# A change to a kernel

A Trainium2 kernel in Tile for eight cores. Each change is traced through the code before it is run; then its result is given, and at the end why.

## The inputs

From the reference program:

~~~python
D_MODEL = 1024
BATCH = 1
SEQ = 512
DEPTH = 2
GRID_W = 64
CTX_LEN = 256
N_MIXERS = 2
N_HEADS = 16
HEAD_DIM = D_MODEL // N_HEADS
NA_KH = 8
NA_KW = 16
SWA_KV_HEADS = 4
SWA_GROUP = N_HEADS // SWA_KV_HEADS
SWA_WINDOW = 128
SWA_BLOCK = 128
D_FF = 4 * D_MODEL
ROPE_BASE = 10000.0
NORM_EPS = 1e-6
NEG_INF = -1e30
N_NA_LAYERS = (DEPTH + 1) // 2
N_SWA_LAYERS = DEPTH // 2
kernel_name = "hybrid_natten_swa_prefix_dit"
_drawn_inputs = setup_float32
def setup_float32(seed: int = 0) -> dict:
    key = jax.random.key(0)
    ks = jax.random.split(key, 24)
    f = jnp.float32
    d = D_MODEL
    kv_w = SWA_KV_HEADS * HEAD_DIM
    def nrm(k, shape, scale):
        return jax.random.normal(k, shape, f) * scale
    return {
        "x": nrm(ks[0], (BATCH, SEQ, d), 1.0),
        "c": nrm(ks[1], (BATCH, d), 1.0),
        "ctx": nrm(ks[2], (BATCH, CTX_LEN, d), 1.0),
        "c_ctx": nrm(ks[3], (d,), 1.0),
        "ada_w": nrm(ks[4], (DEPTH, d, 6 * d), 0.5 * d ** -0.5),
        "ada_b": nrm(ks[5], (DEPTH, 6 * d), 0.02),
        "g_mix": 1.0 + nrm(ks[6], (DEPTH, d), 0.02),
        "g_mlp": 1.0 + nrm(ks[7], (DEPTH, d), 0.02),
        "mlp_w1": nrm(ks[8], (DEPTH, d, D_FF), d ** -0.5),
        "mlp_w2": nrm(ks[9], (DEPTH, D_FF, d), D_FF ** -0.5),
        "na_wqkv": nrm(ks[10], (N_NA_LAYERS, d, 3 * d), d ** -0.5),
        "na_q_gain": 1.0 + nrm(ks[11], (N_NA_LAYERS, HEAD_DIM), 0.02),
        "na_k_gain": 1.0 + nrm(ks[12], (N_NA_LAYERS, HEAD_DIM), 0.02),
        "na_rpb": nrm(ks[13], (N_NA_LAYERS, N_HEADS, 2 * NA_KH - 1, 2 * NA_KW - 1), 0.1),
        "na_wo": nrm(ks[14], (N_NA_LAYERS, d, d), d ** -0.5),
        "swa_wqkv": nrm(ks[15], (N_SWA_LAYERS, d, d + 2 * kv_w), d ** -0.5),
        "swa_q_gain": 1.0 + nrm(ks[16], (N_SWA_LAYERS, HEAD_DIM), 0.02),
        "swa_k_gain": 1.0 + nrm(ks[17], (N_SWA_LAYERS, HEAD_DIM), 0.02),
        "swa_sink": nrm(ks[18], (N_SWA_LAYERS, N_HEADS), 0.5),
        "swa_wo": nrm(ks[19], (N_SWA_LAYERS, d, d), d ** -0.5),
    }
def setup_float32(seed=0):
    import zlib
    import numpy as np
    out = dict(_drawn_inputs(seed))
    spreads = {}
    factors = {'g_mix': 8.0,
     'g_mlp': 4.422,
     'na_q_gain': 8.0,
     'na_k_gain': 8.0,
     'na_rpb': 8.0,
     'swa_q_gain': 8.0,
     'swa_k_gain': 8.0,
     'swa_sink': 8.0}
    for name, (base, spread) in spreads.items():
        noise = np.random.default_rng([zlib.crc32(name.encode()), seed]).standard_normal(out[name].shape)
        drawn = base * np.exp(spread * noise) if base else spread * noise
        out[name] = __import__('jax').numpy.asarray(drawn.astype(out[name].dtype))
    for name, factor in factors.items():
        out[name] = (out[name] * factor).astype(out[name].dtype)
    return out
def setup_inputs():
    return {k: jnp.asarray(v).astype(jnp.bfloat16) for k, v in setup_float32(0).items()}
~~~

## The kernel

This version passes the check below. Parts that the changes do not touch are left out, as marked.

~~~python
import numpy as np
import ml_dtypes
from concourse import mybir
import concourse.bass as bass
BF = mybir.dt.bfloat16
F32 = mybir.dt.float32
FR = mybir.dt.float32r
I32 = mybir.dt.int32
AF = mybir.ActivationFunctionType
ALU = mybir.AluOpType
AX = mybir.AxisListType
G8 = [list(range(8))]
ALL = ("core_a", "core_b", "hbm")
EPS = 1e-6
NEG = -1e30
MAGIC = 1597463007
def input_shard_spec():
    return {
        "c": (None, ALL),
        "c_ctx": (ALL,),
        "ada_w": (None, ALL, None),
        "na_rpb": (None, ALL, None, None),
        "na_wo": (None, None, ALL),
        "swa_wo": (None, None, ALL),
        "swa_sink": (None, ALL),
        "mlp_w1": (None, None, ALL),
        "mlp_w2": (None, ALL, None),
    }
# ... lines 29 to 56 left out
def kernel(tc, ins, outs):
    nc = tc.nc
    V, S, P, T = nc.vector, nc.scalar, nc.gpsimd, nc.tensor
# ... lines 60 to 65 left out
    with ExitStack() as es:
        ET = mybir.EngineType
# ... lines 68 to 73 left out
        def sb(shape, dt, name=None):
            cnt[0] += 1
            return pool.tile(shape, dt, name=name or f"t{cnt[0]}")
        def wk(shape, dt, tag, bufs=2):
            cnt[0] += 1
            return work.tile(shape, dt, name=f"w{cnt[0]}", tag=tag, bufs=bufs)
        def tg(shape, dt, tag):
            cnt[0] += 1
            return pool.tile(shape, dt, name=f"g{cnt[0]}", tag=tag)
        def ps(shape, dt=F32):
            cnt[0] += 1
            return psp.tile(shape, dt, name=f"p{cnt[0]}", tag="ps")
        def psS(dt=F32):
            cnt[0] += 1
            return pss.tile([128, 1024], dt, name=f"s{cnt[0]}", tag="S")
        narrow = [False]
        held = [None]
        def aux():
            return ps([128, 512]) if narrow[0] else psS()
        def after(inst, dep):
            tc.add_manual_dep(inst.ins, dep.ins.name, mybir.DependencyInfo(
                mybir.DependencyClass.Sync, mybir.DependencyReason.DATA), reason="load order")
        def bcast(dst, src, pat, stream, kind="repeat"):
            with tc.collective(replica_groups=G8, shared_outs=[dst], sems=1, stream=stream) as cc:
                (recv,) = cc.sems
                inc = cc.remote_dma_broadcast_einops(dst, src, remote_sem=recv, **{kind: pat})
                return cc.wait_inc(recv, inc, acquire=[dst])
        AGP = "R p f -> S p R f"
# ... lines 102 to 126 left out
        def wq_load(m):
            return nc.sync.dma_start(out=wq0[:, :, m * 128:m * 128 + 128],
                                     in_=ins["na_wqkv"][0].rearrange("(k p) f -> p k f", p=128)[:, :, bass.ds(pid * 128 + m * 1024, 128)])
# ... lines 130 to 160 left out
        X = sb([128, 2, 272], BF, "X")
# ... lines 162 to 174 left out
        def chained(inst, depth=2):
            after(inst, chain[-depth])
            chain.append(inst)
# ... lines 178 to 180 left out
        def load_layer(i):
            depth = 2 - i
            wo[i] = sb([128, 8, 128], BF)
            w1[i] = sb([128, 8, 512], BF) if i == 0 else tg([128, 8, 512], BF, "whi0")
            w2[i] = sb([128, 4, 1024], BF) if i == 0 else tg([128, 4, 1024], BF, "whi1")
            chained(nc.sync.dma_start(out=wo[i][:], in_=ins["na_wo" if i == 0 else "swa_wo"][0].rearrange("(k p) f -> p k f", p=128)), depth)
            w1v = ins["mlp_w1"][i].rearrange("(k p) f -> p k f", p=128)
            w2v = ins["mlp_w2"][i].rearrange("(k p) f -> p k f", p=128)
            for q in range(2):
                chained(nc.sync.dma_start(out=w1[i][:, q * 4:q * 4 + 4, :], in_=w1v[:, q * 4:q * 4 + 4, :]), depth)
            for q in range(2):
                chained(nc.sync.dma_start(out=w2[i][:, q * 2:q * 2 + 2, :], in_=w2v[:, q * 2:q * 2 + 2, :]), depth)
# ... lines 193 to 195 left out
        def x_in(c, key, t0, g, ev):
            pt = psS(BF)
            for e in range(2):
                for j in range(2):
                    T.transpose(pt[:, e * 256 + j * 128:e * 256 + j * 128 + 128], xt[c][:, j, (g * 2 + e) * 128:(g * 2 + e) * 128 + 128], idb)
            dst = uG[key][:, g * 2:g * 2 + 2, t0 * 128:t0 * 128 + 256]
            src = pt[:, 0:512].rearrange("p (e t) -> p e t", e=2)
            if ev is V:
                V.tensor_copy(dst, src)
            else:
                S.copy(dst, src)
        def x_sq(c, key, t0):
            for j in range(2):
                sq = wk([128, 1024], BF, "sq", 1)
                S.activation(sq[:], xt[c][:, j, :], AF.Square, accum_out=ms0[key][:, t0 + j:t0 + j + 1])
        SQ = {}
        def ssq_send(c):
            pq = aux()[:, 0:2]
            for j in range(2):
                T.matmul(pq[:, j:j + 1], SQ[c][:, j * 128:j * 128 + 128], onesc[:], start=True, stop=True)
            def post():
                own_ = sb([128, 2], F32)
                V.tensor_copy(own_[:], pq)
                allq = sb([128, 8, 2], F32)
                bcast(allq[:], own_[:], AGP, "q" + c)
                QQ[c] = allq
            return post
# ... lines 223 to 235 left out
        def stats_b(st, keep=0):
            nt = st["nt"]
            pr = aux()
            for j in range(nt):
                T.matmul(pr[0:2, j * 128:j * 128 + 128], st["st2"][:, j, :], idb, start=True, stop=True)
            for _ in range(keep):
                T.matmul(pr[:, 512:768], idb, big[:, 0:256], start=True, stop=True)
            rows = sb([2, nt * 128], BF)
            st["rows"] = rows
            return lambda: S.copy(rows[:], pr[0:2, 0:nt * 128])
        def st_a(c):
            ms = sb([128, 2], F32)
            V.tensor_reduce(ms[:], QQ[c][:].rearrange("p r j -> p j r"), AX.X, ALU.add)
            ST[c] = stats_a(ms, 2, VV[c])
        def st_b(c, keep=0):
            return stats_b(ST[c], keep)
        QQ, ST = {}, {}
        VV = {"C": 1, "A": 0, "B": 0}
# ... lines 254 to 268 left out
        def brow_a(shG, w, width):
            nb = width // 128
            pb = aux()
            for m in range(nb):
                for k in range(8):
                    T.matmul(pb[:, m * 2:m * 2 + 2], w[:, k, m * 128:m * 128 + 128], shG[:, k, :], start=(k == 0), stop=(k == 7))
            col = sb([128, 2 * nb], BF)
            return (col, nb), lambda: V.tensor_copy(col[:], pb[:, 0:2 * nb])
        def brow_b(cn):
            col, nb = cn
            pb = aux()
            for m in range(nb):
                T.matmul(pb[0:2, m * 128:m * 128 + 128], col[:, m * 2:m * 2 + 2], idb, start=True, stop=True)
            r = sb([2, nb * 128], BF)
            return r, lambda: S.copy(r[:], pb[0:2, 0:nb * 128])
        def do(f):
            p = f()
            if p:
                p()
        whi, wlo = {}, {}
        def fold(v):
            whi[v] = tg([128, 8, 384], BF, f"whi{v}")
            wlo[v] = tg([128, 8, 256], BF, f"wlo{v}")
            for k in range(8):
                if v == 1 and k % 2 == 0:
                    S.activation(whi[v][:, k, :], wq0[:, k, :], AF.Copy, scale=a0[:, k, v:v + 1])
                else:
                    V.tensor_scalar(whi[v][:, k, :], wq0[:, k, :], a0[:, k, v:v + 1], None, ALU.mult)
        def fold_lo(v):
            for k in range(8):
                V.scalar_tensor_tensor(wlo[v][:, k, :], wq0[:, k, 0:256], a0[:, k, v:v + 1], whi[v][:, k, 0:256], ALU.mult, ALU.subtract)
# ... lines 300 to 316 left out
        def own_mods2(layer, rec, js):
            vT = vBT[:]
            nm = len(js)
            md = sb([128, nm, 2], F32)
            V.tensor_reduce(md[:].rearrange("p m v -> p (m v)"), rec[:].rearrange("p r f -> p f r"), AX.X, ALU.add)
            V.tensor_tensor(md[:], md[:], vT[:, layer * 6 + js[0]:layer * 6 + js[-1] + 1].unsqueeze(2).to_broadcast([128, nm, 2]), ALU.add)
            for mi, j in enumerate(js):
                own[layer, j] = md[:, mi, :]
        def amul(layer, j, grow):
            a = sb([128, 2], F32)
            V.tensor_scalar(a[:], own[layer, j], 1.0, vBT[:, grow - 24:grow - 23], ALU.add, ALU.mult)
            return a
        def gather_sh(lst, stream):
            n = len(lst)
            s_ = sb([128, n, 2], F32)
            for i, (l, j) in enumerate(lst):
                V.tensor_copy(s_[:, i, :], own[l, j])
            g = sb([128, 8, n * 2], F32)
            bcast(g[:], s_[:].rearrange("p n v -> p (n v)"), AGP, stream)
            return g
        def gather_sh2(g, n):
            res = []
            for i in range(n):
                b = sb([128, 8, 2], BF)
                V.tensor_copy(b[:], g[:, :, i * 2:i * 2 + 2])
                res.append(b)
            return res
        gqk = sb([128, 1], F32, "gqk")
        vBT = sb([128, 18], F32, "vBT")
        def vec_t():
            vps = psS(BF)
            T.transpose(vps[:, 0:18], vec[:], idb[0:18, 0:18])
            V.tensor_copy(vBT[:], vps[:, 0:18])
            V.scalar_tensor_tensor(gqk[:], vBT[:, 16:17], 0.125, vBT[:, 17:18], ALU.mult, ALU.mult)
        def warm(n):
            w = held[0] or aux()
            for _ in range(n):
                T.matmul(w[:, 0:256], idb, big[:, 0:256], start=True, stop=True)
        QB = {}
# ... lines 356 to 360 left out
        def qkv0_hi(c, v, tiles, zs, ks):
            for k in ks:
                for z, j in zip(zs, tiles):
                    T.matmul(z[:], uG[c][:, k, j * 128:j * 128 + 128], whi[v][:, k, :], start=(k == 0), stop=False)
        def qkv0_lo(c, v, tiles, zs, ks):
            for k in ks:
                for z, j in zip(zs, tiles):
                    T.matmul(z[:, 0:256], uG[c][:, k, j * 128:j * 128 + 128], wlo[v][:, k, :], start=False, stop=False)
        def qkv0_b(c, zs, tiles):
            st = sx[c]
            for i, j in enumerate(tiles):
                T.matmul(zs[i][:], st["rows"][:, j * 128:j * 128 + 128], b0[:], start=False, stop=True)
        def qkv0_fin(c, zs, tiles, late=False):
# ... lines 374 to 385 left out
            def post():
                qns = []
                for i, j in enumerate(tiles):
                    qn = wk([128, 256], FR, "qn", 4)
                    qns.append(qn)
                    V.tensor_tensor(qn[:].rearrange("p (h d) -> p h d", h=4), zs[i][:, 0:256].rearrange("p (h d) -> p h d", h=4),
                                    rq[:, i * 4:i * 4 + 4].unsqueeze(2).to_broadcast([128, 4, 64]), ALU.mult)
                for i, j in enumerate(tiles):
                    S.activation(Vt[c, j][:], zs[i][:, 256:384], AF.Copy, scale=st["rstd"][:, j:j + 1])
                QB["q"] = qns
                return qns
            return post if late else post()
        def qkv0_tr(c, qns, tiles):
            pt = aux()
            for i, qn in enumerate(qns):
                T.matmul(pt[:, i * 128:i * 128 + 128], qn[:, 0:128], idr[:], start=True, stop=True)
                T.matmul(pt[:, 256 + i * 128:384 + i * 128], qn[:, 128:256], idr[:], start=True, stop=True)
            tok = slice(tiles[0] * 128, tiles[0] * 128 + 256)
            def post():
                S.activation(qT[c][:, tok], pt[:, 0:256], AF.Copy, scale=gqk[:])
                V.tensor_copy(kT[c][:, tok], pt[:, 256:512])
            return post
        ucnt = [0]
        class Unit:
            def __init__(self, smm, n, vts, po, hh, post, o=0):
                self.o = o
                self.smm, self.n, self.vts, self.po, self.hh, self.post = smm, n, vts, po, hh, post
                self.i = ucnt[0]
                ucnt[0] += 1
            def s(self):
                self.sp = psS()
                self.smm(self.sp)
            def mx(self):
                self.nm = wk([128, 1], F32, "nm", 4)
                V.reduce_max(self.nm[:], self.sp[:, self.o:self.o + self.n], AX.X, negate=True)
                self.pr = wk([128, 641], BF, "pr", 3)
                self.l = wk([128, 1], F32, "l", 4)
                S.activation(self.pr[:, 0:self.n], self.sp[:, self.o:self.o + self.n], AF.Exp, bias=self.nm[:], accum_out=self.l[:])
            def norm(self):
                w = len(self.vts) * 128
                V.reciprocal(self.l[:], self.l[:])
                self.pn = wk([128, 640], BF, "pn", 3)
                V.tensor_scalar(self.pn[:, 0:w], self.pr[:, 0:w], self.l[:], None, ALU.mult)
            def tr(self):
                w = len(self.vts) * 128
                tp = ps([128, w], BF)
                for t in range(len(self.vts)):
                    T.transpose(tp[:, t * 128:t * 128 + 128], self.pn[:, t * 128:t * 128 + 128], idb)
                self.PT = wk([128, 640], BF, "PT", 4)
                if self.i % 4:
                    S.copy(self.PT[:, 0:w], tp[:])
                else:
                    V.tensor_copy(self.PT[:, 0:w], tp[:])
            def pv(self):
                hh = self.hh
                if hh == 0:
                    self.po.append(ps([128, 128]))
                po = self.po[0]
                for t, vt in enumerate(self.vts):
                    T.matmul(po[hh * 64:hh * 64 + 64, :], vt, self.PT[:, t * 128:t * 128 + 128], start=(t == 0), stop=(t == len(self.vts) - 1))
# ... lines 446 to 475 left out
        def ag_o(c):
            oG[c] = tg([128, 8, 256], BF, "re" + c)
            bcast(oG[c][:], oT[c][:], AGP, c)
        def ev_o(c, b, last):
            def f(po):
                V.tensor_copy(oT[c][:, b * 128:b * 128 + 128], po[:])
                if last:
                    ag_o(c)
            return f
        def units_ctx():
            us = []
            for b in range(2):
                po = []
                for hh in range(2):
                    hs = slice(hh * 64, hh * 64 + 64)
                    def smm(sp, hs=hs, b=b):
                        T.matmul(sp[:, 0:256], qT["C"][hs, b * 128:b * 128 + 128], kT["C"][hs, :], start=True, stop=True)
                    us.append(Unit(smm, 256, [Vt["C", j][:, hs] for j in range(2)], po, hh, ev_o("C", b, b == 1) if hh else None))
            return us
# ... lines 495 to 502 left out
                    def smm(sp, hs=hs, b=b, hh=hh, w0=w0):
                        q = qT["L"][hs, b * 128:b * 128 + 128]
                        T.matmul(sp[:, 0:256], rev, Bt[:, hh, (0, 1, 1, 2)[b], :], start=True, stop=False)
                        T.matmul(sp[:, 0:256], q, kT["L"][hs, w0:w0 + 256], start=False, stop=True)
                        T.matmul(sp[:, 256:512], q, kT["C"][hs, :], start=True, stop=True)
# ... lines 508 to 541 left out
        HB = lambda ks: qkv0_hi("L", 0, (2, 3), zB, ks)
        LB = lambda ks: (lambda: qkv0_lo("L", 0, (2, 3), zB, ks))
# ... lines 544 to 551 left out
        def fin_b():
            qkv0_b("L", zB, (2, 3))
            return qkv0_fin("L", zB, (2, 3), True)
        def tr_b():
            do(lambda: qkv0_tr("L", QB["q"], (2, 3)))
            for i, s_ in enumerate((64, 192, 320)):
                a, b = s_ // 128, s_ // 128 + 1
                P.tensor_copy(Vs[i][0:64, :], Vt["L", a][64:128, :])
                P.tensor_copy(Vs[i][64:128, :], Vt["L", b][0:64, :])
        def mods_0():
            QB["rec"] = own_mods(0, adaw0, [2, 3, 4, 5], "m")
# ... lines 563 to 569 left out
        def mods0_a():
            own_mods2(0, QB["rec"], [2, 3, 4, 5])
            a_mlp0[0] = amul(0, 4, 38)
            g0[0] = gather_sh([(0, 3)], "m")
        def mods0_b():
            sh_m0[0] = gather_sh2(g0[0], 1)[0]
        hin = {"C": xTo["C"][:], "A": xTo["L"][:, 0:256], "B": xTo["L"][:, 256:512]}
        H, HID, PART, REC, T2 = {}, {}, {}, {}, {}
        def put_u(c, u):
            g = tg([128, 8, 256], BF, "ug" + c)
            bcast(g[:], u[:], AGP, c)
            uG[c] = g
        def put_sq(c, hn):
            SQ[c] = wk([128, 256], BF, "sqs", 2)
            S.activation(SQ[c][:], hn, AF.Square)
        def send_u(c, hn, a, v):
            u = tg([128, 256], BF, "us" + c)
            S.activation(u[:], hn, AF.Copy, scale=a[:, v:v + 1])
            put_u(c, u)
            put_sq(c, hn)
        GA = {}
# ... lines 591 to 600 left out
            def post():
                u = tg([128, 256], BF, "us" + c)
                V.scalar_tensor_tensor(u[:], py[:], GA[layer][:, v:v + 1], ha[:], ALU.mult, ALU.add)
                put_u(c, u)
                hn = sb([128, 256], FR if layer else F32)
                V.scalar_tensor_tensor(hn[:], py[:], own[layer, 2][:, v:v + 1], hin[c], ALU.mult, ALU.add)
                H[c] = hn
                put_sq(c, hn[:])
            return post
        PZ = {}
        def mlp1_k(c, layer, ms):
            for m in ms:
                if m % 2 == 0:
                    PZ[c] = ps([128, 512])
                pz = PZ[c, m] = PZ[c][:, m % 2 * 256:m % 2 * 256 + 256]
                ms_ = slice(m * 128, m * 128 + 128)
                for k in range(8):
                    T.matmul(pz, w1[layer][:, k, ms_], uG[c][:, k, :], start=(k == 0 and m % 2 == 0), stop=False)
        def mlp1_b(c, layer, brows, ms):
            if c not in HID or HID[c][1] != layer:
                HID[c] = (tg([128, 4, 256], BF, "hi" + c), layer)
            hid = HID[c][0]
            for m in ms:
                T.matmul(PZ[c, m], brows[:, m * 128:m * 128 + 128], ST[c]["rows"][:], start=False, stop=(m % 2 == 1))
            def post():
                for m in ms:
                    rl = wk([128, 256], F32, "rl", 3)
                    S.activation(rl[:], PZ[c, m], AF.Relu)
                    V.tensor_tensor(hid[:, m, :], rl[:], rl[:], ALU.mult)
            return post
        def mlp1(c, layer, brows, ms):
            mlp1_k(c, layer, ms)
            return mlp1_b(c, layer, brows, ms)
        def mlp2(c, layer, s2s):
            hid = HID[c][0]
# ... lines 636 to 649 left out
        def a2a(c, layer):
            rec = tg([128, 8, 256], BF, "re" + c)
            bcast(rec[:], PART[c][:], A2AP, c, kind="rearrange")
            REC[c] = rec
            t2_make(c, layer)
        def t2_make(c, layer):
            pr2 = psS()
            for j in range(2):
                T.matmul(pr2[:, j * 128:j * 128 + 128], ST[c]["r2"][:, j:j + 1].to_broadcast([128, 128]), idr[:], start=True, stop=True)
            t2 = tg([128, 256], F32, "t2" + c)
            S.activation(t2[:], pr2[:, 0:256], AF.Copy, scale=own[layer, 5][:, VV[c]:VV[c] + 1])
            T2[c] = t2
        def red_mm(c, wide=False):
            py = psS()[:, 0:256] if wide else ps([128, 256])[:]
            for r in range(8):
                T.matmul(py, idb, REC[c][:, r, :], start=(r == 0), stop=(r == 7))
            return py
        def red(c):
            py = red_mm(c)
            tmp = wk([128, 256], F32, "rt", 3)
            V.tensor_tensor(tmp[:], py, T2[c][:], ALU.mult)
            return tmp
        bm = {}
        def bm0():
            bm[0], cp = brow_b(bm["c"])
            return cp
        def bm0_a():
            bm["c"], cp = brow_a(sh_m0[0], w1[0], 512)
            return cp
        mods_0()
        run_units(units_ctx() + units_lat(), {
# ... lines 681 to 689 left out
            9: [bm0, lambda: ssq_send("C"), lambda: warm(4)],
            10: [lambda: mlp1_k("C", 0, (0,))],
            11: [lambda: st_a("C"), lambda: mlp1_k("C", 0, (1,))],
            12: [lambda: do(lambda: st_b("C")), lambda: wo_u("A", 0, a_mlp0[0])],
            13: [lambda: mlp1_b("C", 0, bm[0], (0, 1)), lambda: mlp1("C", 0, bm[0], (2, 3))],
        }, 2, 2)
        a_mlp0 = a_mlp0[0]
# ... lines 697 to 710 left out
        st_a("A")
        mlp1_k("A", 0, (0,))
        do(lambda: st_b("A"))
        mlp1_k("A", 0, (1,))
        do(lambda: mlp1_b("A", 0, bm[0], (0, 1)))
        do(lambda: ssq_send("B"))
        do(lambda: mlp1("A", 0, bm[0], (2, 3)))
        gbq = sb([128, 2, 64], F32, "gbq")
        P.tensor_scalar(gbq[:, 0, :], gb[:, 0, :], 0.125, None, ALU.mult)
# ... lines 720 to 732 left out
        HP = {}
        def h_pre(c):
            ha = wk([128, 256], F32, "ha")
            S.activation(ha[:], H[c][:], AF.Copy, scale=a_mix1[:, 0:1])
            t2a = wk([128, 256], F32, "t2a")
            S.activation(t2a[:], T2[c][:], AF.Copy, scale=a_mix1[:, 0:1])
            HP[c] = ha, t2a
# ... lines 740 to 763 left out
        a2a("A", 0)
        mlp1_k("B", 0, (0,))
        do(lambda: st_b("B"))
        mlp1_k("B", 0, (1,))
        do(lambda: mlp1_b("B", 0, bm[0], (0, 1)))
        own_mods2(1, rec1, [0, 1, 2, 3, 4, 5])
        a_mix1 = amul(1, 1, 37)
        a_mlp1 = amul(1, 4, 39)
        g1 = gather_sh([(1, 0), (1, 3)], "m")
        send_u("C", hC[:], a_mix1, 1)
        do(lambda: mlp1("B", 0, bm[0], (2, 3)))
        do(lambda: ssq_send("C"))
        h_pre("A")
# ... lines 777 to 789 left out
        ZC, FC = [], {}
        def qkv1c_k():
            for j in range(2):
                z = ps([128, 128])
                ZC.append(z)
                tok = slice(j * 128, j * 128 + 128)
                for k in range(8):
                    T.matmul(z[:], uG["C"][:, k, tok], wq1[:, k, 128:256], start=(k == 0), stop=False)
        def qkv1c_b():
            for j in range(2):
                T.matmul(ZC[j][:], ST["C"]["rows"][:, j * 128:j * 128 + 128], b_q1[:, 128:256], start=False, stop=True)
        def qkv1c_fin():
            stC = ST["C"]
            ssc = wk([128, 2], F32, "ssc")
            rq = wk([128, 2], F32, "rqc")
            for j in range(2):
                sq = wk([128, 64], F32, "csq")
                S.activation(sq[:], ZC[j][:, 0:64], AF.Square, accum_out=ssc[:, j:j + 1])
            for j in range(2):
                S.activation(ssc[:, j:j + 1], ssc[:, j:j + 1], AF.Ln, bias=stC["epsms"][:, j:j + 1], scale=1.0 / 64)
            S.activation(rq[:], ssc[:], AF.Exp, scale=-0.5)
            for j in range(2):
                S.activation(Vc[j][:], ZC[j][:, 64:128], AF.Copy, scale=stC["rstd"][:, j:j + 1])
            FC["rq"] = rq
        def qkv1c_fin2():
            rq = FC["rq"]
            kns = []
            for j in range(2):
                kn = wk([128, 2, 64], FR, "kn")
                V.scalar_tensor_tensor(kn[:], ZC[j][:, 0:64].unsqueeze(1).to_broadcast([128, 2, 64]), rq[:, j:j + 1],
                                       gbq[:, 1, :].unsqueeze(1).to_broadcast([128, 2, 64]), ALU.mult, ALU.mult)
                kns.append(kn)
            FC["kn"] = kns
        def qkv1c_tr():
            pt = psS()
            for j in range(2):
                T.matmul(pt[:, j * 128:j * 128 + 128], FC["kn"][j][:].rearrange("p a d -> p (a d)"), idr[:], start=True, stop=True)
            return lambda: V.tensor_copy(kcT[:], pt[:, 0:256])
        ZS, FQ = {}, {}
        def qkv1_mm(c, js=(0, 1)):
            ZS.setdefault(c, [])
            for j in js:
                z = ps([128, 256])
                ZS[c].append(z)
                tok = slice(j * 128, j * 128 + 128)
                for k in range(8):
                    T.matmul(z[:], uG[c][:, k, tok], wq1[:, k, :], start=(k == 0), stop=False)
        def qkv1_rot(c, ci):
            st, zs = ST[c], ZS[c]
            ss = wk([128, 2, 3], F32, "ss1")
            ln = wk([128, 2, 3], F32, "ln1")
            rq = wk([128, 6], F32, "rq1")
            sw = lambda ap, s_: ap.rearrange("p (ha s f) -> p ha s f", s=2, f=16)[:, :, s_, :]
            t1s = []
            for j in range(2):
                T.matmul(zs[j][:], st["rows"][:, j * 128:j * 128 + 128], b_q1[:], start=False, stop=True)
            def squares(j):
                for h_ in range(3):
                    sq = wk([128, 64], F32, "qsq1", 3)
                    S.activation(sq[:], zs[j][:, h_ * 64:h_ * 64 + 64], AF.Square, accum_out=ss[:, j, h_:h_ + 1])
            def rotate(j):
                t1 = wk([128, 192], F32, "rt1", 4)
                t2 = wk([128, 192], F32, "rt2", 4)
                jj = ci * 2 + j
                V.tensor_tensor(t1[:], zs[j][:, 0:192], rA[:, jj].rearrange("p h d -> p (h d)"), ALU.mult)
                for s_ in range(2):
                    V.tensor_tensor(sw(t2[:], s_), sw(zs[j][:, 0:192], 1 - s_), sw(rB[:, jj].rearrange("p h d -> p (h d)"), s_), ALU.mult)
                V.tensor_tensor(t1[:], t1[:], t2[:], ALU.add)
                t1s.append(t1)
            squares(1)
            rotate(0)
            squares(0)
            rotate(1)
            for j in (1, 0):
                S.activation(ln[:, j, :], ss[:, j, :], AF.Ln, bias=st["epsms"][:, j:j + 1], scale=1.0 / 64)
            S.activation(rq[:], ln[:].rearrange("p a b -> p (a b)"), AF.Exp, scale=-0.5)
            FQ[c] = (t1s, rq)
        def qkv1_norm(c):
            st, zs = ST[c], ZS[c]
            t1s, rq = FQ[c]
            qks = [wk([128, 4, 64], FR, "qk1", 4) for _ in range(2)]
            t3 = lambda j: t1s[j][:].rearrange("p (h d) -> p h d", h=3)
            V.tensor_tensor(qks[0][:, 0:2], t3(0)[:, 0:2], rq[:, 0:2].unsqueeze(2).to_broadcast([128, 2, 64]), ALU.mult)
            for h_ in range(2):
                S.activation(qks[1][:, h_], t3(1)[:, h_], AF.Copy, scale=rq[:, 3 + h_:4 + h_])
            V.tensor_scalar(qks[0][:, 2:4], t3(0)[:, 2:3].to_broadcast([128, 2, 64]), rq[:, 2:3], None, ALU.mult)
            V.tensor_scalar(qks[1][:, 2:4], t3(1)[:, 2:3].to_broadcast([128, 2, 64]), rq[:, 5:6], None, ALU.mult)
            FQ[c] = qks
        def qkv1_v(c):
            st, zs = ST[c], ZS[c]
            vvs = []
            for j in range(2):
                vv = wk([128, 64], BF, "vv", 4)
                S.activation(vv[:], zs[j][:, 192:256], AF.Copy, scale=st["rstd"][:, j:j + 1])
                vvs.append(vv)
            FQ[c] = (FQ[c], vvs)
        def qkv1_tr(c, ci, pt, pv_):
            qks, vvs = FQ[c]
            for j in range(2):
                qkf = qks[j][:].rearrange("p a d -> p (a d)")
                T.matmul(pt[:, j * 128:j * 128 + 128], qkf[:, 0:128], idr[:], start=True, stop=True)
                T.matmul(pt[:, 256 + j * 128:256 + j * 128 + 128], qkf[:, 128:256], idr[:], start=True, stop=True)
                T.transpose(pv_[0:64, j * 128:j * 128 + 128], vvs[j][:], idb)
            nat = lambda ap: ap.rearrange("p (r c) -> p r c", r=8)[:, :, ci * 32:ci * 32 + 32]
            src = lambda ap: ap.rearrange("p (c r) -> p r c", r=8)
            def post():
                S.copy(nat(q1T[:]), src(pt[:, 0:256]))
                V.tensor_copy(nat(k1T[:]), src(pt[:, 256:512]))
                S.copy(nat(v1T[:]), src(pv_[0:64, 0:256]))
            return post
        qkv1c_k()
        cq1, cp = brow_a(sh_q1, wq1, 256)
        cp()
        do(lambda: st_b("C"))
        qkv1_mm("A", (0,))
        b_q1, cp = brow_b(cq1)
        cp()
        qkv1_mm("A", (1,))
        qkv1c_b()
        h_pre("B")
        st_a("A")
        qkv1c_fin()
        h_next("B", 1)
        do(lambda: st_b("A", 12))
        qkv1c_fin2()
        do(lambda: ssq_send("B"))
        do(qkv1c_tr)
        qkv1_rot("A", 0)
        warm(6)
        st_a("B")
        qkv1_mm("B")
        qkv1_norm("A")
        do(lambda: st_b("B"))
        qkv1_v("A")
        qkv1_rot("B", 1)
        do(lambda: qkv1_tr("A", 0, ps([128, 512]), ps([128, 256], BF)))
        qkv1_norm("B")
        qkv1_v("B")
        warm(18)
        do(lambda: qkv1_tr("B", 1, psS(), ps([128, 256], BF)))
        warm(8)
        def v_nat():
            pt = ps([128, 4, 64], BF)
            for t in range(4):
                T.transpose(pt[:, t, :], v1T[:, t * 128:t * 128 + 128], idb[0:64, 0:64])
            return lambda: V.tensor_copy(V1[:], pt[:])
        hin = {"A": h1[:, 0:256], "B": h1[:, 256:512]}
        oT = {"A": sb([128, 256], BF, "o1A"), "B": sb([128, 256], BF, "o1B")}
        def units1(js):
            us = []
            for j in js:
                lo, hi = max(0, j - 1), min(3, j + 1)
                w = (hi - lo + 1) * 128
                po = []
                for hh in range(2):
                    hs = slice(hh * 64, hh * 64 + 64)
                    def smm(sp, hs=hs, j=j, hh=hh, lo=lo, hi=hi, w=w):
                        q = q1T[hs, j * 128:j * 128 + 128]
                        o = 512 - w
                        T.matmul(sp[:, o:512], q, k1T[hs, lo * 128:hi * 128 + 128], start=True, stop=False)
                        if j > 0:
                            T.matmul(sp[:, o:o + 128], idb, mlo, start=False, stop=(j == 3))
                        if j < 3:
                            T.matmul(sp[:, 384:512], idb, mup, start=False, stop=True)
                        T.matmul(sp[:, 512:768], q, kcT[hs, :], start=True, stop=True)
                        T.matmul(sp[:, 768:769], onesr[:], sinkr[:, hh:hh + 1], start=True, stop=True)
                    vts = [V1[:, t, :] for t in range(lo, hi + 1)] + [Vc[0][:], Vc[1][:]]
                    us.append(Unit(smm, w + 257, vts, po, hh, ev_o("AB"[j // 2], j % 2, j % 2 == 1) if hh else None, 512 - w))
            return us
        def bm1():
            bm[1], cp = brow_b(bm["c"])
            cp()
        def bm1_a():
            bm["c"], cp = brow_a(sh_m1, w1[1], 512)
            return cp
        run_units(units1((0, 1, 2, 3)), {
            0: [v_nat, lambda: warm(12)],
            1: [lambda: warm(6)],
            2: [lambda: warm(4)],
            3: [lambda: warm(3)],
            4: [lambda: warm(3)],
            5: [lambda: warm(2), bm1_a],
            6: [lambda: warm(2)],
            7: [bm1, lambda: wo_u("A", 1, a_mlp1)],
            8: [lambda: warm(6)],
            9: [lambda: do(lambda: ssq_send("A")), lambda: warm(6)],
        }, 2, 0)
        b_m1 = bm[1]
        mlp1_k("A", 1, (0, 1, 2))
        st_a("A")
        do(lambda: st_b("A"))
        do(lambda: wo_u("B", 1, a_mlp1))
        do(lambda: mlp1_b("A", 1, b_m1, (0, 1)))
        mlp1_k("A", 1, (3,))
        do(lambda: mlp1_b("A", 1, b_m1, (2, 3)))
        do(lambda: ssq_send("B"))
        mlp2("A", 1, (0, 1))
        st_a("B")
        mlp2("A", 1, (2, 3))
        a2a("A", 1)
        mlp1_k("B", 1, (0,))
        do(lambda: st_b("B"))
        mlp1_k("B", 1, (1,))
        do(lambda: mlp1_b("B", 1, b_m1, (0, 1)))
        do(lambda: mlp1("B", 1, b_m1, (2, 3)))
        def mlp2_h(h):
            hid = HID["B"][0]
            part = tg([128, 8, 128], BF, ("ugB", "ugA")[h])
            for s4 in range(2):
                pz = ps([128, 512])
                for e in range(4):
                    s_ = s4 * 4 + e
                    for m in range(4):
                        T.matmul(pz[:, e * 128:e * 128 + 128], w2[1][:, m, s_ * 128:s_ * 128 + 128], hid[:, m, h * 128:h * 128 + 128], start=(m == 0), stop=(m == 3))
                dst = part[:, s4 * 4:s4 * 4 + 4, :].rearrange("p s f -> p (s f)")
                if s4:
                    last = S.copy(dst, pz[:])
                else:
                    V.tensor_copy(dst, pz[:])
            rec = tg([128, 8, 128], BF, ("reB", "reC")[h])
            bcast(rec[:], part[:], A2AP, "B" if h else "C", kind="rearrange")
            REC["B", h] = rec
            return last
        def final_0(hc):
            pt = psS()
            T.matmul(pt[:, 0:128], hc, idr[:], start=True, stop=False)
            return pt
        def final_1(rec, t2, n, tag):
            py = ps([128, n])
            for r in range(8):
                T.matmul(py[:], idb, rec[:, r, :], start=(r == 0), stop=(r == 7))
            hf = tg([128, n], BF, tag)
            V.tensor_tensor(hf[:], py[:], t2, ALU.mult)
            return hf
        def final_2(hf, pt, hc, nj, t0, ftag, tag, stream):
            T.matmul(pt[:, 0:128], hf[:, 0:128], idb, start=False, stop=True)
            if nj == 2:
                T.matmul(pt[:, 128:256], hc, idr[:], start=True, stop=False)
                T.matmul(pt[:, 128:256], hf[:, 128:256], idb, start=False, stop=True)
            fin = tg([128, nj, 128], BF, ftag)
            cp = V.tensor_copy(fin[:].rearrange("p j f -> p (j f)"), pt[:, 0:nj * 128])
            fg = tg([128, nj, 8, 128], BF, tag)
            bcast(fg[:], fin[:], "R p j f -> S p j R f", stream)
            def store(j, dep=None):
                d = nc.sync.dma_start(out=out[0, t0 + j * 128:t0 + j * 128 + 128, :], in_=fg[:, j, :, :].rearrange("p r f -> p (r f)"))
                if dep is not None:
                    after(d, dep)
            return cp, store
        hA, hB = H["A"], H["B"]
        fA = final_1(REC["A"], T2["A"][:], 256, "usA")
        pA = final_0(hA[:, 0:128])
        t2_make("B", 1)
        mlp2_h(0)
        _, out_a = final_2(fA, pA, hA[:, 128:256], 2, 0, "hiC", "wlo0", "A")
        lst = mlp2_h(1)
        pB = [final_0(hB[:, h * 128:h * 128 + 128]) for h in range(2)]
        for h in range(2):
            fB = final_1(REC["B", h], T2["B"][:, h * 128:h * 128 + 128], 128, ("usB", "usC")[h])
            cp, out_b = final_2(fB, pB[h], None, 1, 256 + h * 128, ("hiA", "hiB")[h], ("ugC", "ugL")[h], "C" if h else "B")
            if h == 0:
                out_a(0, lst)
                out_a(1, cp)
            out_b(0)
~~~

## The check

Each version is built for the chip and then run in the instruction-level simulator with its race detector on. The run must end, and the outputs must be finite and agree with the reference within bounds. A version can fail by a data race, a semaphore race, a deadlock, NaN or inf, wrong values, a read of memory that it has not written, or a refusal by the build. The simulator fills memory that was never written with NaN and refuses most reads of bytes that still belong to an earlier tile. Tile gives a tile its slot at its first write; tiles of one tag take their slots in the order in which the code first writes them, while other ready work may be reordered; a deadlock over slots is found when the kernel is built.

## Change 1, to the kernel above

~~~diff
--- before.py
+++ after.py
@@ -991,7 +991,6 @@
         do(lambda: st_b("B"))
         mlp1_k("B", 1, (1,))
         do(lambda: mlp1_b("B", 1, b_m1, (0, 1)))
-        do(lambda: mlp1("B", 1, b_m1, (2, 3)))
         def mlp2_h(h):
             hid = HID["B"][0]
             part = tg([128, 8, 128], BF, ("ugB", "ugA")[h])
@@ -1035,18 +1034,21 @@
                 if dep is not None:
                     after(d, dep)
             return cp, store
+        mlp1_k("B", 1, (2,))
         hA, hB = H["A"], H["B"]
         fA = final_1(REC["A"], T2["A"][:], 256, "usA")
+        mlp1_k("B", 1, (3,))
+        do(lambda: mlp1_b("B", 1, b_m1, (2, 3)))
         pA = final_0(hA[:, 0:128])
+        _, out_a = final_2(fA, pA, hA[:, 128:256], 2, 0, "hiC", "wlo0", "A")
         t2_make("B", 1)
         mlp2_h(0)
-        _, out_a = final_2(fA, pA, hA[:, 128:256], 2, 0, "hiC", "wlo0", "A")
-        lst = mlp2_h(1)
+        out_a(0)
+        mlp2_h(1)
         pB = [final_0(hB[:, h * 128:h * 128 + 128]) for h in range(2)]
         for h in range(2):
             fB = final_1(REC["B", h], T2["B"][:, h * 128:h * 128 + 128], 128, ("usB", "usC")[h])
             cp, out_b = final_2(fB, pB[h], None, 1, 256 + h * 128, ("hiA", "hiB")[h], ("ugC", "ugL")[h], "C" if h else "B")
             if h == 0:
-                out_a(0, lst)
                 out_a(1, cp)
             out_b(0)
~~~

### Trace

1. Hunks in order.
   - `do(lambda: mlp1("B", 1, b_m1, (2, 3)))` leaves its place before `mlp2_h`. Touched: one "ps" bank, "hiB" rows 2 and 3, "rl".
   - `mlp1_k("B", 1, (2,))` comes back before `final_1`. `mlp1_k("B", 1, (3,))` and `mlp1_b(..., (2, 3))` come back after it.
   - `final_2` for A moves ahead of `t2_make("B", 1)` and `mlp2_h(0)`. Touched: "S", "hiC", "wlo0", stream "A".
   - `out_a(0)` follows `mlp2_h(0)` and loses its `lst` dependency; `lst` disappears. `out_a(1, cp)` stays.

2. Does the split hidden product keep its accumulation? For m=2, `if m % 2 == 0` gives a fresh `ps([128, 512])`, 2048 B, one bank. The first matmul (k=0) has start=True and clears the bank's bits; k=1..7 add to columns 0:256. `final_1` then takes its own "ps" tile, so its start at r=0 falls in another bank. For m=3, `PZ["B"]` is still the m=2 tile, columns 256:512, start=False throughout. The Trainium skill's PSUM page says that a matmul without the first flag overwrites where the bit is clear and adds where it is set. So k=0 overwrites and k=1..7 add. The bias rows add last, with stop at m=3. Sums are intact.

3. Is any of that bank's key overwritten? `PZ["B", 0]` and `PZ["B", 1]` were consumed by the preceding `do(lambda: mlp1_b("B", 1, b_m1, (0, 1)))`, whose post runs at once. `HID["B"][1]` equals 1 by then, so the (2, 3) call makes no new "hiB" tile and fills rows 2 and 3 of the old one. `mlp2_h` reads m=0..3 only after that call. Closed by program order and tracked dependencies.

4. Can "ps" slots lock? In first-write order: PZ for m=0/1, PZ for m=2/3, `py`, then two `pz` per half, then one more `py` per h in the last loop. PZ(2,3) needs m=3 and the Relu reads; `py` needs `REC["A"]` and `T2["A"]`. Only two tiles are open together, and the passing code elsewhere holds more (`ZC` two plus `ZS`). PE may stall at `py` for the A exchange, but that exchange was sent by `a2a("A", 1)` from PART["A"], earlier on every core, and does not need m=3 of B. No cycle.

5. "S" slots: `pA` is first written by `final_0`, finished by `final_2`'s matmuls and drained by its V copy. Then comes `pr2` of `t2_make`, drained by one activation, then the two `pB`. Formerly `pA` stayed open across `pr2`; now the overlap is smaller. Two simultaneous `pB` are unchanged.

6. Does `pA` sum correctly? Columns 0:128: start=True from `hc`, then `hf` with start=False. Columns 128:256 then start a new group, clearing the bank's bits only after the first group has ended. Values stay.

7. Tags moved earlier. "usA" and "hiC" replace `u` of A and HID of C; their readers are earlier in the code. "wlo0" is 8×256×2 = 4096 B; `fg` is 2×8×128×2 = 4096 B, and its printed readers are the `qkv0_lo` matmuls. "ugB" for `part` waits for all reads of `uG["B"]`; the last is now `mlp1_k("B", 1, (3,))`, still before `mlp2_h(0)`. "hiB" for the last `fin` comes after `mlp2_h(1)`.

8. Do collectives change order within a stream? "A": a2a, then the final gather. "C": half 0, then final h=1. "B": half 1, then final h=0. Each sequence is as before; only the A gather precedes the C exchange, identically on all cores. Neither one's input needs the other: `fin` of A needs REC["A"], half 0 needs HID["B"].

9. Was `lst` needed to make `out_a(0)` safe? The store reads `fg[:, 0]`, filled by `bcast`, which ends in `cc.wait_inc(recv, inc, acquire=[dst])`; the dependency on `fg` remains. `after` only added an edge labelled "load order". The output rows 0:128 meet no other store. If the SP queue stalls there, it waits for a gather already issued on all cores. `T2["B"]` is still made before the h loop reads it, and no remaining line names `lst`.

10. Left-out lines (pool sizes, `mlp2`, `h_next`, `wo_u`) are unchanged and not relied on for a fault. The riskiest access is the early store of `fg`, closed by `acquire=[dst]`; next is m=3 without start, closed by the clear at m=2. The forecast is that the version passes.

Verdict before the run: it passes the check (chance of passing: 88 in 100).

### Result

The version passed the check.

## Why change 1 passed

A near version deadlocked:

~~~text
concourse.bass_interp.DeadlockException: Deadlock detected!
Tile p397_1834 (needed by I-1835, InstMatmult from kernel.py::836) is waiting for a slot of tag 'ps' of pool 'ps' (bufs=4); all of that tag's slots are held by p347_1629, p388_1778, p389_1787, p394_1820.
If the tiles on a line above must be live at the same time, raise bufs= for their tag or give some of them another tag.
Core 0, ins I-1836, InstMatmult from kernel.py::836 deadlocked waiting for instruction I-1835, InstMatmult from kernel.py::836 to start in instruction I-1836
Core 0, ins I-1837, InstMatmult from kernel.py::836 deadlocked waiting for instruction I-1836, InstMatmult from kernel.py::836 to start in instruction I-1837
[cut]
~~~

From that version to this one:

~~~diff
--- before.py
+++ after.py
@@ -1035,4 +1035,5 @@
                     after(d, dep)
             return cp, store
+        mlp1_k("B", 1, (2,))
         hA, hB = H["A"], H["B"]
         fA = final_1(REC["A"], T2["A"][:], 256, "usA")
~~~

The place most easily broken is the stale entry in `PZ`. Its keys are `PZ[c, m]`, with no layer, so `PZ["B", 2]` still names layer 0's tile from `do(lambda: mlp1("B", 0, bm[0], (2, 3)))` until something rebinds it. `mlp1_k("B", 1, (2,))` does so: even m runs `PZ[c] = ps([128, 512])`, and m=3 then takes the other half of the same fresh tile.

In the near version m=2 is missing, so `mlp1_b("B", 1, b_m1, (2, 3))` writes and reads the layer-0 tile for m=2, near the end of the kernel. A tile's slot is freed only after all its accessors. That tile therefore keeps one of the four "ps" slots through the layer-1 projections.

The message fits: p388 and p389 are the two `ZC` tiles, p394 is `qkv1_mm("A", (0,))`, and p397 is `qkv1_mm("A", (1,))`; counting `cnt` between them gives exactly these numbers. The fourth holder, p347, must be layer 0's B tile, since that tile is written earlier, is accessed again later and so must hold one of the four slots. `qkv1c_b`, needed before `ZC` is finished, comes after p397 on the tensor queue, so nothing frees a slot.

In the passing version p347 is released after its layer-0 Relu reads, and the two `ZC` and two A tiles exactly fill four slots. The slot count comes from the message, the key rule from the code.

On a chip. No chip run of this version is shown, and a pass in the simulator leaves that open.

The trace in hindsight. Step 2 decided it: `PZ(2,3)` is a fresh tile opened by m=2. Of the keys of `PZ`, step 3 checked only that 0 and 1 were consumed; it did not ask what `PZ["B", 2]` named beforehand, which the near version shows to be the real danger.

Step 4 is false in "Only two tiles are open together": with the m=0/1 Relu reads still pending, that tile, the m=2/3 tile and `py` can make three, still under four. The step also rests on the left-out `mlp2` for PART["A"], which step 10 counts only as unchanged. The result settles the doubts about the early store without `lst` and the reordered gathers, in the simulator only.

To carry over. When a call that allocates a tile and rebinds a dictionary key is moved or split, check that every later read of that key still follows a rebinding in the same layer. A stale key can keep a slot occupied since the earlier layer and deadlock far upstream.
